# A change to a kernel

A Trainium2 kernel in Tile. Each change is traced through the code before it is run; then its result is given, and at the end why.

## The inputs

From the reference program:

~~~python
D_MODEL = 1024
BATCH = 1
SEQ = 256
DEPTH = 2
CHUNK = 64
N_META = 16
CONV_WIDTH = 31
POOL_WINDOWS = (2, 4, 8, 16)
N_POOL_GROUPS = len(POOL_WINDOWS)
POOL_GROUP = D_MODEL // N_POOL_GROUPS
D_FF = 2816
N_EXPERTS = 8
TOP_K = 2
D_FF_EXPERT = 3584
N_MIX_A = (DEPTH + 1) // 2
N_MIX_B = DEPTH // 2
N_DENSE = (DEPTH + 1) // 2
N_MOE = DEPTH // 2
RMS_EPS = 1e-6
LN_EPS = 1e-5
kernel_name = "hybrid_conv_pool_moe_encoder"
_drawn_inputs = setup_inputs
def setup_inputs(seed: int = 0) -> dict:
    key = jax.random.key(seed)
    ks = iter(jax.random.split(key, 32))
    D = D_MODEL
    def nrm(shape, fan_in):
        return jax.random.normal(next(ks), shape, jnp.float32) * (fan_in ** -0.5)
    def gain(shape):
        return 1.0 + 0.05 * jax.random.normal(next(ks), shape, jnp.float32)
    def bias(shape):
        return 0.02 * jax.random.normal(next(ks), shape, jnp.float32)
    return {
        "x": jax.random.normal(next(ks), (BATCH, SEQ, D), jnp.float32),
        "meta_tokens": jax.random.normal(next(ks), (N_META, D), jnp.float32),
        "conv_w_pw1": nrm((N_MIX_A, D, 2 * D), D),
        "conv_b_pw1": bias((N_MIX_A, 2 * D)),
        "conv_w_dw": nrm((N_MIX_A, CONV_WIDTH, D), CONV_WIDTH),
        "conv_b_dw": bias((N_MIX_A, D)),
        "conv_ln_g": gain((N_MIX_A, D)),
        "conv_ln_b": bias((N_MIX_A, D)),
        "conv_w_pw2": nrm((N_MIX_A, D, D), D),
        "conv_b_pw2": bias((N_MIX_A, D)),
        "pool_w_group": nrm((N_MIX_B, N_POOL_GROUPS, POOL_GROUP, POOL_GROUP), POOL_GROUP),
        "pool_scale": gain((N_MIX_B, D)),
        "ffn_w_gate": nrm((N_DENSE, D, D_FF), D),
        "ffn_w_up": nrm((N_DENSE, D, D_FF), D),
        "ffn_w_down": nrm((N_DENSE, D_FF, D), D_FF),
        "moe_w_router": nrm((N_MOE, D, N_EXPERTS), D),
        "moe_w_gate": nrm((N_MOE, N_EXPERTS, D, D_FF_EXPERT), D),
        "moe_w_up": nrm((N_MOE, N_EXPERTS, D, D_FF_EXPERT), D),
        "moe_w_down": nrm((N_MOE, N_EXPERTS, D_FF_EXPERT, D), D_FF_EXPERT),
        "mix_norm_g": gain((DEPTH, D)),
        "ffn_norm_g": gain((DEPTH, D)),
        "final_norm_g": gain((D,)),
    }
def setup_inputs(seed=0):
    import zlib
    import numpy as np
    out = dict(_drawn_inputs(seed))
    spreads = {}
    factors = {'conv_ln_b': 3.159}
    for name, (base, spread) in spreads.items():
        noise = np.random.default_rng([zlib.crc32(name.encode()), seed]).standard_normal(out[name].shape)
        drawn = base * np.exp(spread * noise) if base else spread * noise
        out[name] = __import__('jax').numpy.asarray(drawn.astype(out[name].dtype))
    for name, factor in factors.items():
        out[name] = (out[name] * factor).astype(out[name].dtype)
    return out
~~~

## The kernel

This version passes the check below. Parts that the changes do not touch are left out, as marked.

~~~python
import numpy as np
import concourse.bass as bass
import concourse.tile as tile
from concourse import mybir
F32 = mybir.dt.float32
F32R = mybir.dt.float32r
BF16 = mybir.dt.bfloat16
I32 = mybir.dt.int32
U32 = mybir.dt.uint32
AF = mybir.ActivationFunctionType
OP = mybir.AluOpType
PSUM = bass.MemoryType.PSUM
D = 1024
SEQ = 256
META = 16
T = SEQ + META
KC = D // 128
TAPS = 31
DFF = 2816
FC = DFF // 128
FH = FC // 2
NE = 8
DFE = 3584
FT = DFE // 512
WINDOWS = (2, 4, 8, 16)
RMS_EPS = 1e-6
LN_EPS = 1e-5
RAW, RAW_BUFS, MORE_RAW = 2048, 10, (3, 2)
UNIT, W_BUFS = 1024, 4
AH, MI, AHEAD4, LAG, KG = 3, 3, 12, 2, 4
WARM = [18, 18, 16, 14, 20, 54, 86]
PE_TAPS = ((4, 14), (5, TAPS), (6, TAPS), (7, TAPS))
DG = 8
ABOUT = 5
MID = 3
SECOND_IN, YACC_AT, TABLE_AT, LAST_AHEAD = 3, 4, (0, 2), 3
POOL_AFTER = (2, 4, 6, 7)
COLS = {}
_o = 0
for _n, _w in (("b_pw1", 16), ("w_dw", KC * TAPS), ("b_dw", KC), ("ln_g", KC), ("ln_b", KC),
               ("b_pw2", KC), ("mix_g0", KC), ("mix_g1", KC), ("ffn_g0", KC), ("ffn_g1", KC),
               ("pool_scale", KC), ("w_router", KC * NE)):
    COLS[_n] = slice(_o, _o + _w)
    _o += _w
NSMALL = _o
class Weights:
    def __init__(self, nc, raw_pool, hi_pool, lo_pool, tiles):
        self.nc, self.raw_pool, self.hi_pool, self.lo_pool = nc, raw_pool, hi_pool, lo_pool
        self.tiles, self.units = tiles, []
        for i, (_, sizes) in enumerate(tiles):
            s = 0
            for n in sizes:
                self.units.append((i, s, n))
                s += n
        self.raw, self.home, self.done, self.ahead = {}, {}, {}, W_BUFS
        self.held, self.hold, self.once = None, False, None
        self.loaded = self.n_hi = self.n_lo = self.used = self.freed = 0
    def load(self, pool=None, parts=None):
# ... lines 59 to 63 left out
        t = pool.tile([128, RAW], F32, name="raw")
        s = 0
        if self.loaded == len(self.tiles) - 1:
            parts = [(n, None) for n in sizes]
        for n, behind in parts or [(sum(sizes), None)]:
            self.nc.sync.dma_start(t[:, s:s + n], src[:, s:s + n])
            if behind:
# ... lines 71 to 74 left out
    def hi(self, upto=None):
        end = min(self.freed + self.ahead, len(self.units))
        while self.n_hi < (end if upto is None else min(end, upto)):
            i, s, n = self.units[self.n_hi]
            hi = self.hi_pool.tile([128, UNIT], F32R, name="w_hi")
            lo = self.lo_pool.tile([128, UNIT], F32R, name="w_lo")
            self.nc.scalar.copy(hi[:, :n], self.raw[i][:, s:s + n])
            self.done[self.n_hi] = (hi[:, :n], lo[:, :n])
            self.n_hi += 1
    def first(self, n_units, width):
        for j in range(n_units):
            i, s, n = self.units[j]
            hi = self.hi_pool.tile([128, UNIT], F32R, name="w_hi")
            lo = self.lo_pool.tile([128, UNIT], F32R, name="w_lo")
            self.done[j] = (hi[:, :n], lo[:, :n])
            for c in range(0, n, width):
                yield self.raw[i][:, s + c:s + c + width], hi[:, c:c + width], lo[:, c:c + width]
        self.n_hi = self.n_lo = n_units
        del self.raw[0]
        self.load(self.home[0])
    def lo(self):
        while self.n_lo < self.n_hi:
            i, s, n = self.units[self.n_lo]
            hi, lo = self.done[self.n_lo]
            self.nc.vector.tensor_sub(lo, self.raw[i][:, s:s + n], hi.bitcast(F32))
            self.n_lo += 1
            if self.n_lo == len(self.units) or self.units[self.n_lo][0] != i:
                del self.raw[i]
                if self.home[i] is self.once:
                    pass
                elif self.hold:
                    self.held, self.hold = self.home[i], False
                else:
                    self.load(self.home[i])
    def more(self, pool, stack, i):
        p = pool(stack, "more_raw%d" % i, MORE_RAW[i])
        for _ in range(MORE_RAW[i]):
            self.load(p)
    def scratch(self):
        return self.held.tile([128, RAW], F32, name="raw")
    def resume(self):
        self.load(self.held)
        self.held = None
    def next(self):
        self.used += 1
        assert self.used <= self.n_lo
        return self.done.pop(self.used - 1)
    def release(self, n=1):
        self.freed += n
        self.hi()
def body(tc, xT, w_pw1, w_pw2, w_gu, w_dn, w_pool, m_gate, m_up, m_down, small, final_g, out):
# ... lines 126 to 128 left out
    PE, ACT, DVE, POOL = nc.tensor, nc.scalar, nc.vector, nc.gpsimd
    ctx = ExitStack()
    def pool(stack, name, bufs=1, **kw):
        return stack.enter_context(tc.tile_pool(name=name, bufs=bufs, reuse_waits="tile", **kw))
# ... lines 133 to 139 left out
    sm = dconsts.tile([128, NSMALL], F32)
    nc.scalar.dma_start(sm, small)
    def col(name, i):
        return sm[:, COLS[name]][:, i:i + 1]
    hs = ctx.enter_context(ExitStack())
# ... lines 145 to 147 left out
    h = hp.tile([128, KC, T], F32, name="h")
    def load_x(k):
        nc.sync.dma_start(h[:, k:k + 2], xT[:, k:k + 2])
# ... lines 151 to 163 left out
    def moe_tile(w, i):
        e, f = steps[i]
        for p in range(2):
            tiles.append((w[e, f, p], [1024, 1024]))
# ... lines 168 to 173 left out
    W = Weights(nc, raw_pool, hi_pool, lo_pool, tiles)
    load_x(0)
    W.load(parts=[(256, lambda k=k: load_x(k)) for k in (2, 4, 6)] + [(256, None), (512, None), (512, None)])
    W.load(parts=[(1024, None)] * 2)
    for i in range(2, RAW_BUFS):
        W.load()
    diff = dconsts.tile([128, SEQ], F32)
    POOL.iota(diff, pattern=[[1, SEQ]], base=0, channel_multiplier=-1,
              allow_small_or_imprecise_dtypes=True)
    diff_m = dconsts.tile([META, META], F32)
    POOL.iota(diff_m, pattern=[[1, META]], base=META, channel_multiplier=-1,
              allow_small_or_imprecise_dtypes=True)
    slots = consts.tile([128, 128], F32)
    POOL.iota(slots, pattern=[[1, 128]], base=1, channel_multiplier=0,
              allow_small_or_imprecise_dtypes=True)
    mean = dconsts.tile([128, 128], F32)
    DVE.memset(mean, 1.0 / D)
    avg = dconsts.tile([128, 128], F32)
    DVE.memset(avg, 1.0 / 128)
    neg_avg = dconsts.tile([128, 128], F32)
    DVE.memset(neg_avg, -1.0 / 128)
    ones = consts.tile([128, 128], BF16)
    DVE.memset(ones, 1.0)
    eps = consts.tile([128, 2], F32)
    DVE.memset(eps[:, 0:1], RMS_EPS)
    DVE.memset(eps[:, 1:2], LN_EPS)
    iw = [(consts, dconsts)[i > 0].tile([128, 128 + NE], F32, name="iw%d" % i) for i in range(3)]
    ident = iw[0][:, :128]
    DVE.tensor_scalar(ident, diff[:, :128], 0.0, None, op0=OP.is_equal)
    for t in iw[1:]:
        POOL.tensor_copy(t[:, :128], ident)
    upto = consts.tile([128, 128], BF16)
    DVE.tensor_scalar(upto, diff[:, :128], 0.0, None, op0=OP.is_ge)
    wr = dconsts.tile([128, KC, NE], F32)
    spare = consts.tile([128, 1], F32)
    g1 = consts.tile([128, KC], F32)
    def table(func):
        ACT.activation(spare, eps[:, 0:1], func)
    def rsqrt(dst, ms, e, scratch, n, p=128):
        ev = RMS_EPS if e == 0 else LN_EPS
        s = scratch.tile([p, n], F32, name="rs_s", bufs=1)
        r0 = scratch.tile([p, n], F32, name="rs_r", bufs=1)
        if e:
            ACT.activation(s, ms, AF.Ln, bias=eps[:p, e:e + 1])
            ACT.activation(r0, s, AF.Exp, scale=-0.5)
        else:
            ACT.activation(s, ms, AF.Sqrt, bias=eps[:p, e:e + 1])
            DVE.reciprocal(r0, s)
        t1 = scratch.tile([p, n], F32, name="rs_t", bufs=1)
        DVE.scalar_tensor_tensor(t1, r0, -0.5, r0, op0=OP.mult, op1=OP.mult)
        DVE.scalar_tensor_tensor(t1, ms, ev, t1, op0=OP.add, op1=OP.mult)
        DVE.scalar_tensor_tensor(dst, t1, 1.5, r0, op0=OP.add, op1=OP.mult)
    def warm(ps, n):
        for _ in range(n):
            PE.matmul(ps, lhsT=ones, rhs=ones, start=True, stop=True)
    def mm3(ps, w, x, first, last):
        PE.matmul(ps, lhsT=w[0], rhs=x[0], start=first, stop=False)
        PE.matmul(ps, lhsT=w[0], rhs=x[1], start=False, stop=False)
        PE.matmul(ps, lhsT=w[1], rhs=x[0], start=False, stop=last)
    xh = act.tile([128, KC, T], F32R, name="xh")
    xl = act.tile([128, KC, T], F32R, name="xl")
    rstd = act.tile([128, T], F32, name="rstd")
    ssq = act.tile([128, T], F32, name="ssq")
    def split(hi, lo, src):
        ACT.copy(hi, src)
        DVE.tensor_sub(lo, src, hi.bitcast(F32))
    def scaled_hi(k, src, g):
        ACT.activation(xh[:, k], src, AF.Copy, scale=g)
    def scaled_lo(k, src, g):
        DVE.scalar_tensor_tensor(xl[:, k], src, g, xh[:, k].bitcast(F32), op0=OP.mult,
                                 op1=OP.subtract)
    def blocks(w, n):
        return [t.rearrange("p (k m) -> p k m", k=n) for t in w]
    def column(psum, behind, x=(xh, xl)):
        ps = psum.tile([128, T], F32, name="mm")
        wh, wl = blocks(W.next(), KC)
        for k in range(KC):
            mm3(ps, (wh[:, k], wl[:, k]), (x[0][:, k], x[1][:, k]), k == 0, k == KC - 1)
        if x[0] is not xh:
            return behind(ps)
        W.release()
        behind(ps)
        W.lo()
    def square(src, **kw):
        sq = tmp.tile([128, T], F32, name="sq", bufs=3)
        ACT.activation(sq, src, AF.Square, **kw)
        return sq
    def add_square(total, m, src):
        if m == 0:
            ACT.activation(total, src, AF.Square)
        else:
            DVE.tensor_add(total, total, square(src))
    def add_mean(ps, n, x):
        PE.matmul(ps, lhsT=mean, rhs=x, start=(n == 0), stop=(n == KC - 1))
    with ExitStack() as cs:
# ... lines 269 to 271 left out
        dg_pool = pool(dgs, "dg", 4, side="right")
        psum = pool(cs, "cps", 5, space=PSUM)
        pstat = pool(cs, "cst", 1, space=PSUM)
        u = cv.tile([128, KC, TAPS - 1 + T], F32, name="u")
        v = cv.tile([128, KC, T], F32, name="v")
        POOL.memset(u[:, :, :TAPS - 1], 0.0)
        warm(psum.tile([128, T], F32, name="mm")[:, :128], WARM[5])
        table(AF.Sqrt)
        for (raw, hi, lo), k in zip(W.first(2, 256), range(0, 2 * KC, 2)):
            ACT.copy(hi, raw)
            for i in range(k, min(k + 2, KC)):
                scaled_hi(i, h[:, i], col("mix_g0", i))
                scaled_lo(i, h[:, i], col("mix_g0", i))
                if i == k:
                    DVE.tensor_sub(lo, raw, hi.bitcast(F32))
# ... lines 287 to 289 left out
        ms = pstat.tile([128, T], F32, name="ms")
        active, done, tap_i = [], [], [0]
        on_dve = lambda c: TAPS + (AHEAD4 if c in on_pe else 0)
        def taps(n):
            for _ in range(n):
                if not active:
                    return
                window = range(min(len(active), 3 if len(active) < 4 else 2))
                i = max(window, key=lambda i: (active[i][0] != tap_i[0],
                                               on_dve(active[i][0]) - active[i][1]))
                c, j = active[i]
                tap_i[0] = c
                w = col("w_dw", c * TAPS + j)
                if j == 0:
                    DVE.tensor_scalar(v[:, c], u[:, c, 0:T], w, col("b_dw", c), op0=OP.mult,
                                      op1=OP.add)
                else:
                    DVE.scalar_tensor_tensor(v[:, c], u[:, c, j:j + T], w, v[:, c], op0=OP.mult,
                                             op1=OP.add)
                if j == TAPS - 1:
                    done.append(c)
                    active.pop(i)
                else:
                    active[i] = (c, j + 1)
        on_pe = dict(PE_TAPS)
# ... lines 315 to 317 left out
        def build_diags():
            if not pe_taps:
                return
            group = pe_taps.pop(0)
            t = dg_pool.tile([128, DG, 128], F32, name="dg")
            for i, (c, j) in enumerate(group):
                ACT.activation(t[:, i], ident, AF.Copy, scale=col("w_dw", c * TAPS + j))
            diags.append((group, t))
        sig = {}
        def glu_gate(c, ps):
            a = tmp.tile([128, T], F32, name="hn")
            DVE.tensor_mul(a, ps, rstd)
            sig[c] = tmp.tile([128, T], F32, name="sig")
            ACT.activation(sig[c], a, AF.Sigmoid, bias=col("b_pw1", KC + c))
        def glu(c, ps):
            b = tmp.tile([128, T], F32, name="hn")
            DVE.tensor_mul(b, ps, rstd)
            DVE.scalar_tensor_tensor(u[:, c, TAPS - 1:], b, col("b_pw1", c), sig.pop(c), op0=OP.add,
                                     op1=OP.mult)
        waiting, n_glu = [], [0]
        def evacuate(ps):
            waiting.append(ps)
            if len(waiting) == MI and not n_glu[0]:
                for k in range(2):
                    PE.matmul(ms, lhsT=mean, rhs=v[:, k], start=(k == 0), stop=(k == 1))
                rsqrt(rstd, ms, 0, tmp, T)
                table(AF.Sigmoid)
                W.ahead = W_BUFS
                n_glu[0] = 1
            elif n_glu[0]:
                for _ in range(min(2, len(waiting))):
                    c = (n_glu[0] - 1) // 2
                    if n_glu[0] % 2:
                        glu_gate(c, waiting.pop(0))
                    else:
                        glu(c, waiting.pop(0))
                        if c not in on_pe:
# ... lines 355 to 368 left out
        for _ in range(2 * KC):
            column(psum, evacuate)
        mu = pstat.tile([128, T], F32, name="mu")
        msq = pstat.tile([128, T], F32, name="ms")
        z0 = cv.tile([128, T], F32, name="z0")
        z = lambda c: z0 if c == ABOUT else v[:, c]
        cm, n_sum, shifted = [], [0, 0], []
        def shift():
            while cm and done:
                c = done.pop(0)
                DVE.tensor_sub(z(c), v[:, c], cm[0])
                shifted.append((group_i, c, square(z(c))))
        def sums(lag=0):
            ready = [x for x in shifted if x[0] <= group_i - lag]
            del shifted[:len(ready)]
            for i, total in enumerate((mu, msq)):
                for _, c, sq in ready:
                    add_mean(total, n_sum[i], z(c) if i == 0 else sq)
                    n_sum[i] += 1
        pc, group_i = {}, 0
        while diags:
            group, t = diags.pop(0)
            group_i += 1
            if not diags and not pe_taps:
                table(AF.Ln)
            for i, (c, j) in enumerate(group):
                if j == 0:
                    pc[c] = psum.tile([128, T], F32, name="mm")
                end = j == on_pe[c] - 1
                about = end and c > ABOUT
                PE.matmul(pc[c], lhsT=t[:, i], rhs=u[:, c, j:j + T], start=(j == 0),
                          stop=end and not about)
                if end:
                    b = col("b_dw", c)
                    if about:
                        PE.matmul(pc[c], lhsT=neg_avg, rhs=v[:, ABOUT], start=False, stop=True)
                        shifted.append((group_i, c, square(pc[c], bias=b)))
                    ACT.activation(v[:, c], pc[c], AF.Identity, bias=b)
                    if on_pe[c] < TAPS:
                        active.append((c, j + 1))
                    elif c == ABOUT:
                        done.append(c)
            if ABOUT in done and not cm:
                cm.append(pstat.tile([128, T], F32, name="cm"))
                PE.matmul(cm[0], lhsT=avg, rhs=v[:, ABOUT], start=True, stop=True)
            build_diags()
            taps(DG)
# ... lines 416 to 422 left out
        sh = sx.tile([128, KC, T], F32R, name="sh")
        slo = sx.tile([128, KC, T], F32R, name="slo")
        d2 = tmp.tile([128, T], F32, name="hn")
        ACT.activation(d2, mu, AF.Square)
        var = tmp.tile([128, T], F32, name="sig")
        DVE.tensor_sub(var, msq, d2)
        def centre(k):
            if k < KC:
                DVE.tensor_sub(z(k), z(k), mu)
        centre(0)
        centre(1)
        rsqrt(rstd, var, 1, tmp, T)
        table(AF.Silu)
        warm(psum.tile([128, T], F32, name="mm")[:, :128], WARM[6])
        def normed(k):
            if k < KC:
                DVE.tensor_mul(z(k), z(k), rstd)
        normed(0)
        for k in range(KC):
            normed(k + 1)
            centre(k + 2)
            s = u[:, k, :T]
            ACT.activation(s, z(k), AF.Silu, scale=col("ln_g", k), bias=col("ln_b", k))
            split(sh[:, k], slo[:, k], s)
        table(AF.Sqrt)
        def mixed(m, ps):
            DVE.scalar_tensor_tensor(h[:, m], ps, col("b_pw2", m), h[:, m], op0=OP.add, op1=OP.add)
            scaled_hi(m, h[:, m], col("ffn_g0", m))
            W.lo()
            scaled_lo(m, h[:, m], col("ffn_g0", m))
            add_square(ssq, m, h[:, m])
            W.release()
        ws = [blocks(W.next(), KC) for _ in range(4)]
        ps4 = [psum.tile([128, T], F32, name="mm") for _ in range(4)]
        def mixing(m, k):
            wh, wl = ws[m]
            mm3(ps4[m], (wh[:, k], wl[:, k]), (sh[:, k], slo[:, k]), False, k == KC - 1)
        for k in range(KG):
            for x, parts in ((sh, 2), (slo, 1)):
                for m in range(4):
                    for w in ws[m][:parts]:
                        PE.matmul(ps4[m], lhsT=w[:, k], rhs=x[:, k],
                                  start=k == 0 and x is sh and w is ws[m][0], stop=False)
        for m in range(4):
            for k in range(KG, KC):
                mixing(m, k)
            mixed(m, ps4[m])
        for m in range(4, KC):
            column(psum, lambda ps: mixed(m, ps), (sh, slo))
        W.lo()
    h3 = h[:, :, META:]
    toks = ((0, META, 128), (1, META + 128, 128), (2, 0, META))
    po = pool(dense, "po", side="right")
    y_t = po.tile([128, 2, 768], F32, name="y_t")
    band = po.tile([128, 4, SEQ], F32R, name="band")
    band_m = po.tile([META, 4, META], F32R, name="band_m")
    def make_band(dst, diff, p, n):
        for i, w in enumerate(WINDOWS):
            c0 = tmp.tile([128, T], F32, name="hn")[:p, :n]
            eq = tmp.tile([128, T], F32, name="sig")[:p, :n]
            DVE.tensor_scalar(eq, diff, 0.0, None, op0=OP.is_equal)
            DVE.tensor_scalar(c0, diff, 0.0, 1.0 / w, op0=OP.is_ge, op1=OP.mult)
            DVE.scalar_tensor_tensor(c0, diff, float(w), c0, op0=OP.is_lt, op1=OP.mult)
            DVE.tensor_sub(dst[:, i], c0, eq)
            yield
    def router_weights():
        for k in range(KC):
            DVE.tensor_scalar(wr[:, k], sm[:, COLS["w_router"]][:, k * NE:(k + 1) * NE],
                              col("ffn_g1", k), None, op0=OP.mult)
        yield
    with ExitStack() as cs:
        tmp = pool(cs, "tmp", 2, side="right")
        ff = pool(cs, "ff", side="right")
        psum = pool(cs, "fps", 3, space=PSUM)
        pstat = pool(cs, "fst", 1, space=PSUM)
        ppool = pool(cs, "fpt", 2, space=PSUM)
        gh = ff.tile([128, FH, T], F32R, name="gh")
        gl = ff.tile([128, FH, T], F32R, name="gl")
        ms = pstat.tile([128, T], F32, name="ms")
        sl = {}
        def gate(s, f, ps):
            if s == 0 and f == 0:
                PE.matmul(ms, lhsT=mean, rhs=ssq, start=True, stop=True)
                rsqrt(rstd, ms, 0, tmp, T)
                table(AF.Silu)
            a = tmp.tile([128, T], F32, name="hn")
            DVE.tensor_mul(a, ps, rstd)
            sl[f] = tmp.tile([128, T], F32, name="sig")
            ACT.activation(sl[f], a, AF.Silu)
        def up(f, ps):
            b = tmp.tile([128, T], F32, name="hn")
            DVE.tensor_mul(b, ps, rstd)
            DVE.tensor_mul(b, b, sl.pop(f))
            split(gh[:, f], gl[:, f], b)
        st = pstat.tile([128, 3], F32, name="st")
        def pool_sums():
            for b, t0, _ in toks:
                PE.matmul(st[:, b:b + 1], lhsT=ssq[:, t0:t0 + 128], rhs=mean[:, 0:1], start=True,
                          stop=True)
        ymh = po.tile([META, D], F32R, name="ymh")
        yml = po.tile([META, D], F32R, name="yml")
        def pool_products(g, between=None):
            wh, wl = blocks(W.next(), 2)
            ps = [ppool.tile([128, 256], F32, name="pt") for _ in range(2)]
            ps.append(ppool.tile([META, 256], F32, name="pm", bufs=1))
            for c in range(2):
                k = 2 * g + c
                for b, t0, n in toks:
                    x = (xh[:, k, t0:t0 + n], xl[:, k, t0:t0 + n])
                    mm3(ps[b], x, (wh[:, c], wl[:, c]), c == 0, c == 1)
                if c == 0 and between:
                    between()
            return ps
        bands = chain(router_weights(), make_band(band, diff, 128, SEQ),
                      make_band(band_m, diff_m, META, META))
        for s in range(2):
            for f in range(FH):
                column(psum, lambda ps: gate(s, f, ps))
                column(psum, lambda ps: up(f, ps))
                if s == 0:
                    next(bands, None)
            if s:
                table(AF.Sqrt)
            for m in range(KC):
                ps = psum.tile([128, T], F32, name="mm")
                for k0, n in ((0, 6), (6, 5)):
                    wh, wl = blocks(W.next(), n)
                    for k in range(n):
                        mm3(ps, (wh[:, k], wl[:, k]), (gh[:, k0 + k], gl[:, k0 + k]),
                            k0 + k == 0, k0 + k == FH - 1)
                    if k0 == 0:
# ... lines 554 to 559 left out
                if s == 1:
                    g = col("mix_g1", m)
                    if last:
                        sq = square(h[:, m])
# ... lines 564 to 570 left out
                if s == 1 and m in POOL_AFTER[:-1]:
                    i = POOL_AFTER.index(m)
                    y = pool_products(i)
                    d = slice(i * 256, i * 256 + 256)
                    split(ymh[:, d], yml[:, d], y[2])
                    for b in range(2):
                        ACT.copy(y_t[:, b, d], y[b])
                    W.release()
                    W.lo()
        scratch = psum.tile([128, T], F32, name="mm")[:, :128]
        y = pool_products(3, lambda: (warm(scratch, WARM[0]), pool_sums()))
        warm(scratch, WARM[1])
        rst = po.tile([128, 3], F32, name="rst")
        rsqrt(rst, st, 0, ff, 3)
        yh, yl = (t.rearrange("p k t -> p (k t)")[:, :2 * D].rearrange("p (b d) -> p b d", b=2)
                  for t in (xh, xl))
        def weigh(g, src):
            d = slice(g * 256, g * 256 + 256)
            for b in range(2):
                r, hi, lo = rst[:, b:b + 1], yh[:, b, d], yl[:, b, d]
                ACT.activation(hi, src[b], AF.Copy, scale=r)
                DVE.scalar_tensor_tensor(lo, src[b], r, hi.bitcast(F32), op0=OP.mult,
                                         op1=OP.subtract)
        weigh(3, y)
        d = slice(3 * 256, 4 * 256)
        split(ymh[:, d], yml[:, d], y[2])
        r = rst[:META, 2:3]
        band_mr = po.tile([META, 2, 4, META], F32R, name="band_mr")
        ACT.activation(band_mr[:, 0], band_m, AF.Copy, scale=r)
        DVE.scalar_tensor_tensor(band_mr[:, 1], band_m, r, band_mr[:, 0].bitcast(F32), op0=OP.mult,
                                 op1=OP.subtract)
    W.more(pool, ctx, 0)
    res = pool(ctx, "res")
    xth = res.tile([128, 2, D], F32R, name="xth")
    xtl = res.tile([128, 2, D], F32R, name="xtl")
    rc = res.tile([128, 2, NE, 2], F32, name="rc")
    posm = res.tile([128, 2, NE], F32, name="posm")
    cnt_i = res.tile([128, 1], I32, name="cnt_i")
    rt = pool(ctx, "rt")
    with ExitStack() as cs:
        psum = pool(cs, "pps", 2, space=PSUM)
        ptr = pool(cs, "ptr", 1, space=PSUM)
        lg = rt.tile([128, 2, NE], F32, name="lg")
        tr = {}
        def window(m):
            d = slice(m * 128, m * 128 + 128)
            g = m // 2
            ps = psum.tile([128, SEQ], F32, name="po")
            PE.matmul(ps, lhsT=yh[:, 0, d], rhs=band[:, g], start=True, stop=False)
            PE.matmul(ps, lhsT=yl[:, 0, d], rhs=band[:, g], start=False, stop=False)
            PE.matmul(ps[:, 128:], lhsT=yh[:, 1, d], rhs=band[:, g, :128], start=False, stop=False)
            PE.matmul(ps[:, 128:], lhsT=yl[:, 1, d], rhs=band[:, g, :128], start=False, stop=False)
            mm3(ps[:, :META], (ymh[:, d], yml[:, d]), (band_mr[:, 0, g], band_mr[:, 1, g]), False, True)
            DVE.scalar_tensor_tensor(h3[:, m], ps, col("pool_scale", m), h3[:, m],
                                     op0=OP.mult, op1=OP.add)
        parts = ((6, 7), (0, 1, 2), (3, 4, 5))
        def to_tokens(m):
            i = [m in p for p in parts].index(True)
            j = parts[i].index(m)
            if j == 0:
                tr[i] = ptr.tile([128, 2, 512], F32, name="tr%d" % i)
            o = j * (128 + NE)
            w = iw[order.index(m) % len(iw)]
            for t in range(2):
                PE.matmul(tr[i][:, t, o:o + 128 + NE], lhsT=h3[:, m, t * 128:(t + 1) * 128],
                          rhs=w, start=True, stop=True)
            p = tr[i][:, :, o + 128:o + 128 + NE]
            if m == parts[0][0]:
                DVE.tensor_copy(lg, p)
            else:
                DVE.tensor_add(lg, p, lg)
        def feature_part(i):
            p = parts[i]
            tok = lambda x: x[:, :, p[0] * 128:(p[-1] + 1) * 128].rearrange(
                "p t (k d) -> p t k d", d=128)
            src = tr[i][:, :, :len(p) * (128 + NE)].rearrange("p t (k d) -> p t k d", k=len(p))
            return src[:, :, :, :128], tok(xth), tok(xtl)
        def token_hi(i):
            src, hi, _ = feature_part(i)
            ACT.copy(hi, src)
        def token_lo(i):
            src, hi, lo = feature_part(i)
            DVE.tensor_sub(lo, src, hi.bitcast(F32))
        def token_squares(i):
            src = feature_part(i)[0]
            to = src if i < 2 else feature_part(1)[0]
            for t in range(2):
                ACT.activation(to[:, t], src[:, t], AF.Square, accum_out=sq6[:, i, t:t + 1])
        sq6 = rt.tile([128, 3, 2], F32, name="sq6")
        weigh(0, (y_t[:, 0, 0:256], y_t[:, 1, 0:256]))
        order = [m for p in parts for m in p]
        for i in range(KC + 1):
            if i < KC:
                POOL.tensor_copy(iw[i % len(iw)][:, 128:], wr[:, order[i]])
                window(order[i])
            if i in (0, 2):
                d = slice((i // 2 + 1) * 256, (i // 2 + 2) * 256)
                weigh(i // 2 + 1, (y_t[:, 0, d], y_t[:, 1, d]))
            if i:
                to_tokens(order[i - 1])
            if i == 3:
                token_hi(0)
            if i == 6:
                token_hi(1)
                token_lo(0)
                token_squares(0)
            if i in (4, 5):
                W.release()
                W.lo()
        token_hi(2)
        pp = psum.tile([128, SEQ], F32, name="po")
        warm(pp[:, 128:], WARM[2])
        m8 = rt.tile([128, 2, 8], F32, name="m8")
        ix = rt.tile([128, 2, 8], U32, name="ix")
        for t in range(2):
            DVE.max(m8[:, t], lg[:, t])
        for t in range(2):
            DVE.max_index(ix[:, t], m8[:, t], lg[:, t])
        oh = rt.tile([128, 2, 2, NE], F32, name="oh")
        sel = rt.tile([128, 2, NE], BF16, name="sel")
        ids = rt.tile([128, 2, 2], F32, name="ids")
        DVE.tensor_scalar(ids, ix[:, :, 0:2], 1.0, None, op0=OP.add)
        DVE.tensor_tensor(oh, slots[:, None, None, :NE].to_broadcast([128, 2, 2, NE]),
                          ids[:, :, :, None].to_broadcast([128, 2, 2, NE]), op=OP.is_equal)
        DVE.tensor_add(sel, oh[:, :, 0], oh[:, :, 1])
        for t in range(2):
            ps = pp[:, t * NE:t * NE + NE]
            PE.matmul(ps, lhsT=upto, rhs=sel[:, t], start=True, stop=(t == 0))
            if t:
                PE.matmul(ps, lhsT=ones, rhs=sel[:, 0], start=False, stop=True)
        token_lo(1)
        DVE.tensor_mul(posm, pp[:, :2 * NE].rearrange("p (t e) -> p t e", t=2), sel)
        token_squares(1)
        pc = tr[0][:, 0, 512 - NE:]
        for t in range(2):
            PE.matmul(pc, lhsT=ones, rhs=sel[:, t], start=(t == 0), stop=(t == 1))
        warm(pp[:, 128:], WARM[3])
        def after_assign():
            token_squares(2)
            mxc = rt.tile([128, 1], F32, name="mxc")
            DVE.reduce_max(mxc, pc, axis=mybir.AxisListType.X)
            token_lo(2)
            DVE.tensor_copy(cnt_i, mxc)
    ex = rt.tile([128, 2], F32, name="ex")
    rst = rt.tile([128, 2], F32, name="rst3")
    def factors_of_tokens():
        mst = rt.tile([128, 2], F32, name="mst")
        DVE.tensor_add(mst, sq6[:, 0], sq6[:, 1])
        DVE.tensor_add(mst, mst, sq6[:, 2])
        DVE.tensor_scalar(mst, mst, 1.0 / D, None, op0=OP.mult)
        rsqrt(rst, mst, 0, rt, 2)
        dl = rt.tile([128, 2], F32, name="dl")
        DVE.tensor_sub(dl, m8[:, :, 1], m8[:, :, 0])
        DVE.tensor_mul(dl, dl, rst)
        ACT.activation(ex, dl, AF.Exp)
    def weights_of_tokens():
        den = rt.tile([128, 2], F32, name="den")
        DVE.tensor_scalar(den, ex, 1.0, None, op0=OP.add)
        wt = rt.tile([128, 2, 2], F32, name="wt")
        DVE.reciprocal(wt[:, :, 0], den)
        DVE.tensor_mul(wt[:, :, 1], wt[:, :, 0], ex)
        for t in range(2):
            DVE.tensor_scalar(rc[:, t, :, 0], oh[:, t, 0], wt[:, t, 0:1], None, op0=OP.mult)
            DVE.scalar_tensor_tensor(rc[:, t, :, 0], oh[:, t, 1], wt[:, t, 1:2], rc[:, t, :, 0],
                                     op0=OP.mult, op1=OP.add)
            DVE.tensor_copy(rc[:, t, :, 1], rst[:, t:t + 1].to_broadcast([128, NE]))
        table(AF.Silu)
    dense.close()
    hs.close()
# ... lines 740 to 743 left out
    def assign(P, e, base):
        for t in range(2):
            if base:
                DVE.tensor_scalar(P[:, t], slots, float(base), posm[:, t, e:e + 1], op0=OP.add,
                                  op1=OP.is_equal)
            else:
                DVE.tensor_scalar(P[:, t], slots, posm[:, t, e:e + 1], None, op0=OP.is_equal)
    def pair(ws, xg, k):
        if k not in xg:
            xg[k] = [ws.tile([128, 2, 256], F32R, name="xg%d" % k) for _ in range(2)]
        return xg[k]
    def gather(e, pm, ws, P, xg, own, base, spread=None):
        def assign_both():
            for i in range(2):
                assign(P[:, :, i * 128:(i + 1) * 128], e + i, base)
        def features(kk):
            hi, lo = pair(ws, xg, kk)
            banks = [next(spread) if spread else pm.tile([128, 512], F32, name="m")
# ... lines 762 to 770 left out
            for k in range(2):
                g = g1[:, kk + k:kk + k + 1]
                ACT.activation(hi[:, k], banks[k], AF.Copy, scale=g)
                DVE.scalar_tensor_tensor(lo[:, k], banks[k], g, hi[:, k].bitcast(F32),
                                         op0=OP.mult, op1=OP.subtract)
        def factors(i):
            ps = pm.tile([128, 512], F32, name="m")
            for t in range(2):
                PE.matmul(ps[:, :2], lhsT=P[:, t, i * 128:(i + 1) * 128].bitcast(F32),
                          rhs=rc[:, t, e + i], start=(t == 0), stop=(t == 1))
            if "cr" not in own[i]:
                own[i]["cr"] = ws.tile([128, 2], F32, name="cr")
            DVE.tensor_copy(own[i]["cr"], ps[:, :2])
        def back(i):
            ps = pm.tile([128, 512], F32, name="m")
            for t in range(2):
                PE.transpose(ps[:, t * 128:(t + 1) * 128],
                             P[:, t, i * 128:(i + 1) * 128].bitcast(F32), ident)
            if "PT" not in own[i]:
                own[i]["PT"] = ws.tile([128, 256], F32R, name="PT", bufs=1)
            ACT.copy(own[i]["PT"], ps[:, :256])
        order = (0, 6, 2, 4) if spread else range(0, KC, 2)
        return ([assign_both] + [lambda kk=kk: features(kk) for kk in order],
                [lambda i=i: factors(i) for i in range(2)], [lambda i=i: back(i) for i in range(2)])
    def scatter(py, own, pm, ws):
        y = {}
        def weigh(s, names=("yh", "yl")):
            yh, yl = y[s] = [ws.tile([128, 512], F32R, name=n, bufs=1) for n in names]
            cr = own["cr"][:, 0:1]
            ACT.activation(yh, py[s], AF.Copy, scale=cr)
            DVE.scalar_tensor_tensor(yl, py[s], cr, yh.bitcast(F32), op0=OP.mult, op1=OP.subtract)
        def rows(ps, s, ts=(0, 1)):
            for i in range(2):
                for p, t in zip(ps, ts):
                    PE.matmul(p, lhsT=own["PT"][:, t * 128:(t + 1) * 128], rhs=y[s][i],
                              start=(i == 0), stop=(i == 1))
        def add(t, s):
            ps = pm.tile([128, 512], F32, name="m")
            rows([ps], s, [t])
            c = slice(s * 512, s * 512 + 512)
            DVE.tensor_add(yacc[:, t, c], ps, yacc[:, t, c])
        pieces = []
        for s in range(2):
            pieces += [lambda s=s: weigh(s), lambda: None]
            pieces += [lambda t=t, s=s: add(t, s) for t in range(2)]
        return pieces, weigh, rows
    with ExitStack() as cs:
        ws = pool(cs, "mw", 2)
# ... lines 819 to 823 left out
        def beside():
            W.release()
            if side:
                side.pop(0)()
            W.lo()
        def flip_tiles():
            return [tuple(ws.tile([128, 512], F32R, name=n, bufs=1) for n in ("hh", "hl"))]
        def sums():
            return [py_pool.tile([128, 512], F32, name="py%d" % s) for s in range(2)]
        def start_pair(e, P=None, xg=None, spread=None):
            P = P or ws.tile([128, 2, 256], F32R, name="P", bufs=1)
            xg = {} if xg is None else xg
            own = [{}, {}]
            pieces, factors, backs = gather(e, pm, ws, P, xg, own, 0, spread)
            for i in range(2):
                experts[e + i] = xg, i, own[i], factors[i], backs[i]
            return pieces
        def project(ps, xg, half, mid=None):
            c = slice(half * 128, half * 128 + 128)
            for k in range(KC):
                if k % 2 == 0:
# ... lines 845 to 848 left out
                i = k % 2
                PE.matmul(ps, lhsT=xh[:, i, c], rhs=wh[:, i], start=(k == 0), stop=False)
                PE.matmul(ps, lhsT=xl[:, i, c], rhs=wh[:, i], start=False, stop=False)
                PE.matmul(ps, lhsT=xh[:, i, c], rhs=wl[:, i], start=False, stop=(k == KC - 1))
                if k % 2 and k < KC - 1:
                    beside()
        def flip(h_t, tiles):
            n = 4 // len(tiles)
            for i, (hi, lo) in enumerate(tiles):
                ps = pm.tile([128, 512], F32, name="m")[:, :n * 128]
                for j in range(n):
                    PE.transpose(ps[:, j * 128:(j + 1) * 128],
                                 h_t[:, (i * n + j) * 128:(i * n + j + 1) * 128], ident)
                split(hi, lo, ps)
            return tiles
        def flipped(tiles, j):
            i, j = divmod(j, 4 // len(tiles))
            return [t[:, j * 128:(j + 1) * 128] for t in tiles[i]]
        def down(py, hT, f, mid=None):
            for i in range(8):
# ... lines 869 to 873 left out
                first, last = f == 0 and j == 0, f == FT - 1 and j == 3
                PE.matmul(ps, lhsT=a, rhs=wh[:, j % 2], start=first, stop=False)
                PE.matmul(ps, lhsT=b, rhs=wh[:, j % 2], start=False, stop=False)
                PE.matmul(ps, lhsT=a, rhs=wl[:, j % 2], start=False, stop=last)
# ... lines 878 to 881 left out
        def second_groups():
            count = nc.values_load(cnt_i[0:1, 0:1], min_val=0, max_val=SEQ,
                                   skip_runtime_bounds_check_because="a count of the SEQ tokens")
            P, xg, hT = ws.tile([128, 2, 256], F32R, name="P", bufs=1), {}, flip_tiles()
# ... lines 886 to 890 left out
            pg, pu, *py = [p.tile([128, 512], F32, name=n) for _ in range(2)
                           for p, n in ((pg_pool, "pg"), (pu_pool, "pu"))]
            n_w = [0]
            def products(ps, xs, src, first, last):
                t = w[n_w[0] % 2]
                n_w[0] += 1
                nc.gpsimd.dma_start(t, src)
                for i, x in enumerate(xs):
                    PE.matmul(ps, lhsT=x.bitcast(F32), rhs=t, start=first and i == 0,
                              stop=last and i == len(xs) - 1)
# ... lines 901 to 928 left out
        def banks():
            while True:
                for p, name in ((pm, "m"), (pm, "m"), (pg_pool, "pg"), (pu_pool, "pu")):
                    yield p.tile([128, 512], F32, name=name)
# ... lines 933 to 942 left out
        for e, f in steps:
# ... lines 944 to 949 left out
            if (e, f) == (0, YACC_AT):
                yacc = W.once.tile([128, 2, D], F32, name="raw")
# ... lines 952 to 964 left out
            pg = pg_pool.tile([128, 512], F32, name="pg")
# ... lines 966 to 969 left out
            ht = ws.tile([128, 512], F32, name="ht", bufs=1)
# ... lines 971 to 973 left out
            pu = pu_pool.tile([128, 512], F32, name="pu")
# ... lines 975 to 978 left out
            if prev:
# ... lines 980 to 982 left out
                if last:
                    last_T = [[ws.tile([128, 256], F32R, name="last_T", tag="xg%d" % k, bufs=2)
# ... lines 985 to 993 left out
        pieces, weigh, rows = scatter(py, experts.pop(NE - 1)[2], pm, ws)
        sq = ws.tile([128, 2, 2], F32, name="sq", bufs=1)
        r = ws.tile([128, 2], F32, name="r", bufs=1)
        junk = ws.tile([128, 512], F32, name="junk", tag="ht", bufs=1)
        cols = [slice(s * 512, s * 512 + 512) for s in range(2)]
        sums_of = {}
        def put(s):
            sums_of[s] = [p.tile([128, 512], F32, name=n)
                          for p, n in ((pg_pool, "pg"), (pu_pool, "pu"))]
            rows(sums_of[s], s)
        def add(s, t):
            y = yacc[:, t, cols[s]]
            DVE.tensor_add(y, sums_of[s][t], y)
        def squares(s, t):
            ACT.activation(junk, yacc[:, t, cols[s]], AF.Square, scale=D ** -0.5,
                           accum_out=sq[:, s, t:t + 1])
        o = [ws.tile([128, 512], F32, name="o", tag="xg4") for _ in range(2)]
        def gained(t):
            POOL.tensor_mul(o[t], yacc[:, t, cols[0]], gain[:, :512])
# ... lines 1013 to 1031 left out
        warm(pm.tile([128, 512], F32, name="m")[:, :128], WARM[4])
# ... lines 1033 to 1074 left out
    parts = {"b_pw1": chunks(i["conv_b_pw1"][0]), "w_dw": dw, "b_dw": chunks(i["conv_b_dw"][0]),
             "ln_g": chunks(i["conv_ln_g"][0]), "ln_b": chunks(i["conv_ln_b"][0]),
             "b_pw2": chunks(i["conv_b_pw2"][0]), "mix_g0": chunks(i["mix_norm_g"][0]),
             "mix_g1": chunks(i["mix_norm_g"][1]), "ffn_g0": chunks(i["ffn_norm_g"][0]),
             "ffn_g1": chunks(i["ffn_norm_g"][1]), "pool_scale": chunks(i["pool_scale"][0]),
             "w_router": wr}
# ... lines 1081 to 1083 left out
def kernel(**inputs):
    import concourse.bacc as bacc
    from concourse.bass_utils import run_bass_kernel_spmd
    nc = bacc.Bacc("TRN2", target_bir_lowering=False, num_devices=1)
    arrays = layout({n: np.asarray(v) for n, v in inputs.items()})
    aps = {n: nc.dram_tensor(n, a.shape, mybir.dt.from_np(a.dtype), kind="ExternalInput").ap()
           for n, a in arrays.items()}
    out = nc.dram_tensor("out_0", (SEQ, D), F32, kind="ExternalOutput").ap()
    with tile.TileContext(nc) as tc:
        body(tc, out=out, **aps)
    r = run_bass_kernel_spmd(nc, [arrays], core_ids=[0])
    return r.results[0]["out_0"].reshape(1, SEQ, D)
~~~

## The check

Each version is built for the chip and then run in the instruction-level simulator with its race detector on. The run must end, and the outputs must be finite and agree with the reference within bounds. A version can fail by a data race, a semaphore race, a deadlock, NaN or inf, wrong values, a read of memory that it has not written, or a refusal by the build. The simulator fills memory that was never written with NaN and refuses most reads of bytes that still belong to an earlier tile. Tile gives a tile its slot at its first write; tiles of one tag take their slots in the order in which the code first writes them, while other ready work may be reordered; a deadlock over slots is found when the kernel is built.

## Change 1, to the kernel above

~~~diff
--- before.py
+++ after.py
@@ -28,7 +28,7 @@
 RAW, RAW_BUFS, MORE_RAW = 2048, 10, (3, 2)
 UNIT, W_BUFS = 1024, 4
 AH, MI, AHEAD4, LAG, KG = 3, 3, 12, 2, 4
-WARM = [18, 18, 16, 14, 20, 54, 86]
+WARM = [18, 18, 16, 14, 20, 54, 106]
 PE_TAPS = ((4, 14), (5, TAPS), (6, TAPS), (7, TAPS))
 DG = 8
 ABOUT = 5
@@ -212,13 +212,9 @@
     def rsqrt(dst, ms, e, scratch, n, p=128):
         ev = RMS_EPS if e == 0 else LN_EPS
         s = scratch.tile([p, n], F32, name="rs_s", bufs=1)
+        ACT.activation(s, ms, AF.Sqrt, bias=eps[:p, e:e + 1])
         r0 = scratch.tile([p, n], F32, name="rs_r", bufs=1)
-        if e:
-            ACT.activation(s, ms, AF.Ln, bias=eps[:p, e:e + 1])
-            ACT.activation(r0, s, AF.Exp, scale=-0.5)
-        else:
-            ACT.activation(s, ms, AF.Sqrt, bias=eps[:p, e:e + 1])
-            DVE.reciprocal(r0, s)
+        DVE.reciprocal(r0, s)
         t1 = scratch.tile([p, n], F32, name="rs_t", bufs=1)
         DVE.scalar_tensor_tensor(t1, r0, -0.5, r0, op0=OP.mult, op1=OP.mult)
         DVE.scalar_tensor_tensor(t1, ms, ev, t1, op0=OP.add, op1=OP.mult)
@@ -390,7 +386,7 @@
             group, t = diags.pop(0)
             group_i += 1
             if not diags and not pe_taps:
-                table(AF.Ln)
+                table(AF.Sqrt)
             for i, (c, j) in enumerate(group):
                 if j == 0:
                     pc[c] = psum.tile([128, T], F32, name="mm")
@@ -591,14 +587,28 @@
                 ACT.activation(hi, src[b], AF.Copy, scale=r)
                 DVE.scalar_tensor_tensor(lo, src[b], r, hi.bitcast(F32), op0=OP.mult,
                                          op1=OP.subtract)
-        weigh(3, y)
-        d = slice(3 * 256, 4 * 256)
-        split(ymh[:, d], yml[:, d], y[2])
         r = rst[:META, 2:3]
         band_mr = po.tile([META, 2, 4, META], F32R, name="band_mr")
         ACT.activation(band_mr[:, 0], band_m, AF.Copy, scale=r)
         DVE.scalar_tensor_tensor(band_mr[:, 1], band_m, r, band_mr[:, 0].bitcast(F32), op0=OP.mult,
                                  op1=OP.subtract)
+        weigh(0, (y_t[:, 0, 0:256], y_t[:, 1, 0:256]))
+        def window(m, psum, name):
+            d = slice(m * 128, m * 128 + 128)
+            g = m // 2
+            ps = psum.tile([128, T], F32, name=name)[:, :SEQ]
+            PE.matmul(ps, lhsT=yh[:, 0, d], rhs=band[:, g], start=True, stop=False)
+            PE.matmul(ps, lhsT=yl[:, 0, d], rhs=band[:, g], start=False, stop=False)
+            PE.matmul(ps[:, 128:], lhsT=yh[:, 1, d], rhs=band[:, g, :128], start=False, stop=False)
+            PE.matmul(ps[:, 128:], lhsT=yl[:, 1, d], rhs=band[:, g, :128], start=False, stop=False)
+            mm3(ps[:, :META], (ymh[:, d], yml[:, d]), (band_mr[:, 0, g], band_mr[:, 1, g]), False, True)
+            DVE.scalar_tensor_tensor(h3[:, m], ps, col("pool_scale", m), h3[:, m],
+                                     op0=OP.mult, op1=OP.add)
+        window(0, psum, "mm")
+        weigh(3, y)
+        window(1, psum, "mm")
+        d = slice(3 * 256, 4 * 256)
+        split(ymh[:, d], yml[:, d], y[2])
     W.more(pool, ctx, 0)
     res = pool(ctx, "res")
     xth = res.tile([128, 2, D], F32R, name="xth")
@@ -612,18 +622,7 @@
         ptr = pool(cs, "ptr", 1, space=PSUM)
         lg = rt.tile([128, 2, NE], F32, name="lg")
         tr = {}
-        def window(m):
-            d = slice(m * 128, m * 128 + 128)
-            g = m // 2
-            ps = psum.tile([128, SEQ], F32, name="po")
-            PE.matmul(ps, lhsT=yh[:, 0, d], rhs=band[:, g], start=True, stop=False)
-            PE.matmul(ps, lhsT=yl[:, 0, d], rhs=band[:, g], start=False, stop=False)
-            PE.matmul(ps[:, 128:], lhsT=yh[:, 1, d], rhs=band[:, g, :128], start=False, stop=False)
-            PE.matmul(ps[:, 128:], lhsT=yl[:, 1, d], rhs=band[:, g, :128], start=False, stop=False)
-            mm3(ps[:, :META], (ymh[:, d], yml[:, d]), (band_mr[:, 0, g], band_mr[:, 1, g]), False, True)
-            DVE.scalar_tensor_tensor(h3[:, m], ps, col("pool_scale", m), h3[:, m],
-                                     op0=OP.mult, op1=OP.add)
-        parts = ((6, 7), (0, 1, 2), (3, 4, 5))
+        parts = ((0, 1), (2, 3, 4), (5, 6, 7))
         def to_tokens(m):
             i = [m in p for p in parts].index(True)
             j = parts[i].index(m)
@@ -657,12 +656,12 @@
             for t in range(2):
                 ACT.activation(to[:, t], src[:, t], AF.Square, accum_out=sq6[:, i, t:t + 1])
         sq6 = rt.tile([128, 3, 2], F32, name="sq6")
-        weigh(0, (y_t[:, 0, 0:256], y_t[:, 1, 0:256]))
         order = [m for p in parts for m in p]
         for i in range(KC + 1):
             if i < KC:
                 POOL.tensor_copy(iw[i % len(iw)][:, 128:], wr[:, order[i]])
-                window(order[i])
+                if i > 1:
+                    window(order[i], psum, "po")
             if i in (0, 2):
                 d = slice((i // 2 + 1) * 256, (i // 2 + 2) * 256)
                 weigh(i // 2 + 1, (y_t[:, 0, d], y_t[:, 1, d]))
@@ -674,11 +673,13 @@
                 token_hi(1)
                 token_lo(0)
                 token_squares(0)
+            if i == 7:
+                token_lo(1)
             if i in (4, 5):
                 W.release()
                 W.lo()
         token_hi(2)
-        pp = psum.tile([128, SEQ], F32, name="po")
+        pp = psum.tile([128, T], F32, name="po")
         warm(pp[:, 128:], WARM[2])
         m8 = rt.tile([128, 2, 8], F32, name="m8")
         ix = rt.tile([128, 2, 8], U32, name="ix")
@@ -698,7 +699,6 @@
             PE.matmul(ps, lhsT=upto, rhs=sel[:, t], start=True, stop=(t == 0))
             if t:
                 PE.matmul(ps, lhsT=ones, rhs=sel[:, 0], start=False, stop=True)
-        token_lo(1)
         DVE.tensor_mul(posm, pp[:, :2 * NE].rearrange("p (t e) -> p t e", t=2), sel)
         token_squares(1)
         pc = tr[0][:, 0, 512 - NE:]
~~~

### Trace

1. The diff, in order.
- `WARM[6]` goes from 86 to 106: dummy matmuls into one `mm` bank of `cps`.
- `rsqrt` always takes Sqrt and `DVE.reciprocal`, with the tags `rs_s`, `rs_r`, `rs_t` kept.
- `table(AF.Ln)` becomes `table(AF.Sqrt)`.
- In the dense block, `band_mr` now comes before `weigh(3, y)`; `weigh(0, ...)`, `window(0)` and `window(1)` are added there, on the tag `mm`. `window` takes a pool and a name and allocates `[128, T]`, cut to `[:, :SEQ]`.
- In the routing block the old `window` is removed, `parts` becomes `((0, 1), (2, 3, 4), (5, 6, 7))`, `weigh(0)` leaves, and windows run only for `i > 1`.
- `token_lo(1)` moves to `i == 7`.
- `pp` grows from `[128, SEQ]` to `[128, T]`.

2. `WARM[6]`. `warm(psum.tile([128, T], F32, name="mm")[:, :128], WARM[6])` gives an output of 128 columns for `rhs=ones`, 128 columns. Twenty more complete groups on a throwaway tile alter no value.

3. `rsqrt` with `e == 1`. ACT writes `s` from `var` with bias `eps[:p, 1:2]`, set by `DVE.memset(eps[:, 1:2], LN_EPS)`. DVE writes `r0`, and the three refinement operations read `r0`, `ms`, `ev`. Is the value right? `t1 = -0.5*r0*r0*(ms+ev)`, then `dst = (t1+1.5)*r0`, one Newton step to 1/sqrt(ms+ev). All operands lie in SBUF or a single PSUM tile. The Trainium skill (ScalarE: Activation LUTs) advises reciprocal on VectorE rather than the Rsqrt function, which this form follows. The changed `table` call only preloads.

4. PSUM space in the dense block: `psum` 3 banks, `ms` and `st` 2, `pt` 2, `pm` 1, in all 8. The windows use tag `mm`, 272*4 = 1088 bytes, within one 2048-byte bank. `scratch` holds one of three slots and its last use is `warm(scratch, WARM[1])`, before the windows. No slot cycle appears.

5. Operands of `window(0, psum, "mm")`. `yh[:, 0, 0:128]` and `yh[:, 1, 0:128]` are written by `weigh(0, ...)` from `y_t[:, b, 0:256]`, filled at POOL_AFTER index 0 (m=2). `band` is exhausted well before: the generator yields 1+4+4 = 9 steps over 11 trips of `next(bands, None)`. `ymh[:, 0:256]` is split at m=2. `band_mr` is now written before the window. For `window(1)`, columns 128:256 belong to the same `weigh(0)`. `rst` is written before all of them.

6. Does `weigh(0)` overwrite `xh` still being read? `yh` spans flat elements 0 to 2047 of `xh`; `weigh(0)` writes 0:256 and 1024:1280. The last readers are the products of `pool_products(3)` on k=6, 7, flat 1632 on, and of the earlier `pool_products` calls on k=0 to 5. These are the same tiles, whose dependencies Tile tracks, and `weigh` follows them in the code. The reads are ordered before the writes.

7. `h3[:, 0]` and `h3[:, 1]` are changed earlier than before. Their squares enter `ssq` in the dense loop and `pool_sums` reads only `ssq`, already issued. `m // 2 = 0` selects window width 2 for both. The residual gets each update once, since the later loop skips i = 0 and 1.

8. The loop by hand.
- i=0: copy `wr[:, 0]` to `iw[0]`, `weigh(1)`.
- i=1: copy to `iw[1]`, `to_tokens(0)` with `iw[0]`; `lg` is copied because `m == parts[0][0]` = 0.
- i=2: `window(2)` needs columns 256:384, written at i=0; `weigh(2)`; `to_tokens(1)`.
- i=3: `window(3)`, `to_tokens(2)` opens `tr[1]`, `token_hi(0)` after both features of part 0.
- i=4: `window(4)` uses `weigh(2)` of i=2.
- i=6: `window(6)` uses `weigh(3)` and the last split, both done in the dense block; `token_hi(1)` follows `to_tokens(4)` of i=5.
- i=7: `token_lo(1)` reads `hi` of i=6.
- i=8: `to_tokens(7)`; `token_hi(2)` follows.
`token_squares(1)` overwrites part 1 in place after `token_lo(1)`; `token_squares(2)` writes into part 1, of equal size 3, after that. Sources stay intact until read.

9. Banks of the routing block: `po` 2 and three `tr` tiles of 2 banks each, 8. `pc = tr[0][:, 0, 512 - NE:]` is columns 504:512, while part 0 fills 0:272. Its start clears only bits of a bank already finished. This closes.

10. `pp = psum.tile([128, T], F32, name="po")`. T = 256 + 16 = 272. Unlike `window`, no `[:, :SEQ]` follows. The next line, unchanged, is `warm(pp[:, 128:], WARM[2])`. The slice has 272 - 128 = 144 columns; before the change it had 256 - 128 = 128. `warm` issues `PE.matmul(ps, lhsT=ones, rhs=ones, start=True, stop=True)`, with `ones` `[128, 128]`. The product is 128 by 128, the output operand 128 by 144.

11. Does any line reconcile the widths? Every `warm` call on another tile passes `[:, :128]`: `scratch`, the `cps` calls and the last `m` call. `warm` itself slices nothing. The Trainium skill (TensorE: Matmul & The Clock Gate) states that the moving operand streams N columns to N output columns; 128 moving columns cannot fill 144. `warm(pp[:, 128:], WARM[3])` repeats the mismatch. The Trainium skill does not quote a builder message, but the operand pair is ill formed on every schedule.

12. The remaining `pp` uses, `pp[:, t * NE:t * NE + NE]` and `pp[:, :2 * NE]`, are unaffected; `posm` takes 16 columns.

13. Weighing: the moved windows, squares and weights close, and no race or slot cycle was found. The certain fault is the 144-column output against 128 moving columns, met while the kernel is being constructed. The forecast is a refusal by the build on operand shapes. What remains open is whether the matmul builder compares these sizes; if it does not, the extra 16 columns are never read.

Verdict before the run: the build refuses it (chance of passing: 12 in 100).

### Result

The version was refused by the build.

~~~text
AssertionError: matmul output free dimension mismatch: expected 128 (rhs free dimension), but got 144
  line 1093, in kernel: body(tc, out=out, **aps)
  line 683, in body: warm(pp[:, 128:], WARM[2])
  line 224, in warm: PE.matmul(ps, lhsT=ones, rhs=ones, start=True, stop=True)
~~~

## Trying a fix

Steps 10 and 11 found this fault: `pp` has T = 272 columns, so `pp[:, 128:]` gives the message's 144, while `ones` supplies its 128. The tile needs the `[:, :SEQ]` cut that `window` has, which mends the `WARM[2]` and `WARM[3]` calls together.

~~~diff
--- before.py
+++ after.py
@@ -680,5 +680,5 @@
                 W.lo()
         token_hi(2)
-        pp = psum.tile([128, T], F32, name="po")
+        pp = psum.tile([128, T], F32, name="po")[:, :SEQ]
         warm(pp[:, 128:], WARM[2])
         m8 = rt.tile([128, 2, 8], F32, name="m8")
~~~

With the cut, `pp[:, 128:]` is columns 128 to 255, so both warm-up calls write 128 columns, and the uses of the first 16 keep their places. The tile keeps its size and tag, so the bank total stays at 8. The remaining risk is a fault in the moved windows or the changed `rsqrt` that the refusal hid; the recounted order of `weigh`, `window` and `to_tokens` shows none. Chance of passing: 88 in 100.

The patched version passed the check.

The pass confirms that the width was the fault and that no second fault lay behind it for this check; the patched version was not run on a chip. The patch cures the fault for the check: both calls now get an output of 128 columns. It adds no ordering and gives up no part of the change. Bounding the slice at both calls, as `pp[:, 128:256]`, would also do.

## Why change 1 failed

The output of a matmul like these, with no perf mode set, must have as many free columns as its `rhs`, and the builder enforces this. Before the change `pp` was allocated with SEQ, so its open-ended slice ended at column 256 and had the width of `ones`. The build stopped at the first of the two calls, so nothing ran.

On a chip. The build refuses this version, so no program exists and nothing reaches a chip.

The trace in hindsight. The forecast was right. Steps 10 and 11 decided it: they formed the width of the slice and found no line that reconciles it with `ones`. Step 13 left open whether the matmul builder compares the sizes; the message settles that it does. The recounts hold: 20 more warm matmuls, 9 generator steps in 11 trips, 8 banks in each of the two blocks, and part 0 filling columns 0 to 271 of its bank. The conclusions on the moved windows, `rsqrt` and `token_lo(1)` agree with the pass of the patched version, which keeps all those edits.

To carry over. When a tile's width is changed, recompute every use whose extent follows that width, such as the whole tile or an open-ended slice like `pp[:, 128:]`, and compare the column count with what the operation needs; for the output of a plain matmul that is the column count of its `rhs`.
